# A change to a kernel

A Trainium2 kernel in raw Bass. Each change is traced through the code before it is run; then its result is given, and at the end why.

## The inputs

From the reference program:

~~~python
D_MODEL = 1024
BATCH = 1
SEQ = 1024
DEPTH = 1
DEC_BATCH = 8
DEC_SEQ = 4
PAST_LEN = 1024
PAGE_SIZE = 128
MIX_WIDTH = D_MODEL
GLA_WIDTH = MIX_WIDTH // 2
GLA_HEADS = 4
GLA_DV = GLA_WIDTH // GLA_HEADS
GLA_DK = GLA_DV // 2
GLA_KEY = GLA_HEADS * GLA_DK
GLA_GATE_RANK = 16
GLA_GATE_TAU = 16.0
GLA_CHUNK = 64
DSA_WIDTH = MIX_WIDTH - GLA_WIDTH
DSA_HEADS = 8
DSA_HEAD_DIM = DSA_WIDTH // DSA_HEADS
DSA_KV_HEADS = 2
DSA_KV_WIDTH = DSA_KV_HEADS * DSA_HEAD_DIM
IDX_HEADS = 4
IDX_DIM = 64
TOPK_MAX = 256
Q_BLOCK = 128
N_GROUPS = 4
EXPERTS_PER_GROUP = 4
N_EXPERTS = N_GROUPS * EXPERTS_PER_GROUP
TOP_K_IN_GROUP = 2
D_EXPERT = 256
EPS = 1e-6
IN_SIZES = (GLA_KEY, GLA_KEY, GLA_WIDTH, GLA_GATE_RANK, GLA_WIDTH,
            DSA_WIDTH, DSA_KV_WIDTH, DSA_KV_WIDTH, IDX_HEADS * IDX_DIM, IDX_DIM, IDX_HEADS)
IN_TOTAL = sum(IN_SIZES)
kernel_name = "hymba_gla_dsa_hmoe_adaln_step"
_gather_rows = jax.vmap(lambda a, i: a[i])
~~~

The reference program's inputs, by name, type and shape:

~~~text
x_prompt: float32 [1, 1024, 1024]
x_sample: float32 [8, 4, 1024]
cache_k: float32 [1, 80, 128, 2, 64]
cache_v: float32 [1, 80, 128, 2, 64]
cache_idx_k: float32 [1, 80, 128, 64]
state_gla: float32 [1, 8, 4, 64, 128]
page_table: int32 [8, 8]
c_prompt: float32 [1, 1024]
c_sample: float32 [8, 1024]
w_ada: float32 [1, 1024, 6144]
b_ada: float32 [1, 6144]
norm1_g: float32 [1, 1024]
w_in: float32 [1, 1024, 2644]
w_gla_gate2: float32 [1, 16, 256]
b_gla_gate: float32 [1, 256]
gla_norm_g: float32 [1, 128]
w_out: float32 [1, 1024, 1024]
norm2_g: float32 [1, 1024]
w_route_group: float32 [1, 1024, 4]
b_route_group: float32 [1, 4]
w_route_expert: float32 [1, 1024, 16]
b_route_expert: float32 [1, 16]
w_exp_gate: float32 [1, 16, 1024, 256]
w_exp_up: float32 [1, 16, 1024, 256]
w_exp_down: float32 [1, 16, 256, 1024]
final_norm_g: float32 [1024]
~~~

## The kernel

This version passes the check below. Parts that the changes do not touch are left out, as marked.

~~~python
from contextlib import ExitStack
import numpy as np
import concourse.bass as bass
from concourse import mybir
F32 = mybir.dt.float32
F16 = mybir.dt.float16
BF16 = mybir.dt.bfloat16
U16 = mybir.dt.uint16
I32 = mybir.dt.int32
ALU = mybir.AluOpType
ACT = mybir.ActivationFunctionType
AX = mybir.AxisListType
P = 128
# ... lines 14 to 18 left out
NS = NSEQ * DT
NT = SEQ // P
TILES = NT + 1
TOK = SEQ + NS
PAGES = 8
PAST = PAGES * P
LS = PAST + NS
# ... lines 26 to 31 left out
HD = 64
# ... lines 33 to 40 left out
assert BLOCKS == 4 * STREAM
# ... lines 42 to 49 left out
HIGH_BITS, LOW_BITS = 15, 16
# ... lines 51 to 56 left out
def constants():
# ... lines 58 to 61 left out
    parts = {
# ... lines 63 to 79 left out
        "low_bits": np.broadcast_to([2.0 ** (LOW_BITS - 1 - i) for i in range(LOW_BITS)], (P, LOW_BITS)),
# ... lines 81 to 83 left out
    place, at = {}, 0
# ... lines 85 to 88 left out
    bits = np.broadcast_to(np.array([1 << (30 - i) for i in range(HIGH_BITS)] + [BLK - 1, -BLK], np.int32), (P, HIGH_BITS + 2))
    return np.ascontiguousarray(table), place, np.ascontiguousarray(bits)
def projections():
    jobs = [("tm_dsa", i, 0) for i in range(TILES)]
    jobs += [("iq", m, c) for m in range(2) for c in range(2)]
    jobs += [("iq_samp", 0, 0)]
    first = len(jobs)
    jobs += [("glr", 0, c) for c in range(3)]
    jobs += [("gate", m, c) for m in range(2) for c in range(3)]
    jobs += [("gqk_part", 0, 0)] + [("gqk", m, c) for m in range(4) for c in range(3)]
    jobs += [("gv", 0, 0), ("gv_part", 0, 0)] + [("gv", i, 0) for i in range(1, TILES)]
    second = len(jobs)
    for i in range(TILES):
        jobs += [("gr", i, 0)] + [("dq", i - GQ, 0)] * (GQ <= i < 2 * GQ) + [("gr_part", 0, 0)] * (i == NT - 1)
    third = len(jobs)
    jobs += [("dq_part", 0, 0), ("dq", 0, 1)]
    jobs += [("dq", m, 2) for m in range(4)]
    jobs += [("dq", m, 1) for m in range(1, 4)]
    return jobs, first, second, third
INDEX_JOBS = [(i, s0, min(512, P * (i + 1) - s0)) for i in range(TOPK // P, NT) for s0 in range(0, P * (i + 1), 512)]
class Own:
    def __init__(self, engine, sem):
        self.engine, self.sem, self.n = engine, sem, 0
    def did(self, instruction):
        instruction.then_inc(self.sem, 1)
        self.n += 1
        return self.n
    def wait(self, n=None):
        self.engine.wait_ge(self.sem, self.n if n is None else n)
def hybrid_decoder_step(nc, place, a, a_out):
    jobs, first_gla, first_gr, first_dq = projections()
    n_jobs = len(jobs)
    job_of = {j: n for n, j in enumerate(jobs)}
    first_gqk = job_of["gqk_part", 0, 0]
    n_gqk = job_of["gv", 0, 0] - first_gqk
# ... lines 124 to 126 left out
    with ExitStack() as ctx:
        def sb(name, shape, dt=F32):
            return ctx.enter_context(nc.sbuf_tensor(name, shape, dt))
        def sem(name):
            return ctx.enter_context(nc.semaphore(name))
        def sems(name, n):
            return [sem(f"{name}{i}") for i in range(n)]
        n_const = sum(w for _, w in place.values())
        const = sb("const", [P, n_const])
# ... lines 136 to 138 left out
        bits = sb("bits", [P, HIGH_BITS + 2], I32)
        pages = sb("pages", [1, NSEQ * PAGES], I32)
        c_t = sb("c_t", [P, KT, QUAD])
        w_glr = sb("w_glr", [P, KT, QUAD])
        b_gate = sb("b_gate", [P, 2])
        gla_g = sb("gla_g", [P, 1])
        ss = sb("ss", [P, TILES])
        rstd = sb("rstd", [P, TILES])
        norm1_t = sb("norm1_t", [P, KT])
        shift1_t = sb("shift1_t", [P, KT, 1 + NSEQ])
        gain1_t = sb("gain1_t", [P, KT, 1 + NSEQ])
        iw = sb("iw", [P, TILES, GQ])
        ik_twice = sb("ik_twice", [P, 2, 2, HD])
        marks = sb("marks", [P, 2, LS], U16)
        REP, HT, W, KS, G = 0, 7168, 15616, 23808, 38208
        END = G + 10944
        mem = sb("mem", [P, END])
        def at(offset, *shape, r=P):
            n = int(np.prod(shape))
            assert offset + n <= END
            v = mem[0:r, offset:offset + n]
            if len(shape) == 1:
                return v
            names = "abcd"[:len(shape)]
            return v.rearrange(f"p ({' '.join(names)}) -> p {' '.join(names)}",
                               **{names[i]: shape[i] for i in range(1, len(shape))})
# ... lines 165 to 167 left out
        ada_m1 = at(KS + 6004, ADA_C)
# ... lines 169 to 172 left out
        dkv = at(KS, TILES, 256)
        dk_t = at(KS + 2304, TOK)
        ik_t = at(KS + 3360, TOK)
        iq_t = at(KS + 4416, 2, TOK)
        ik_rows = at(KS + 6528, TILES, HD)
        glr_t = at(KS + 7104, TOK)
        w_g2 = at(KS + 8160, 256)
        samp_part = at(KS + 7616, GW)
        out_part = at(G + 7168, 2, GW)
        MASK = KS + 8416
        mask_at = [MASK + P * (i * (i + 1) // 2) for i in range(TILES)]
        score = [at(mask_at[i], P * (i + 1)) for i in range(NT)] + [at(mask_at[NT], LS)]
        assert mask_at[NT] + LS <= G
        width_before = {i: sum(P * (k + 1) for k in range(2, i)) for i in range(2, TILES)}
        n_halves = width_before[NT] + LS
        assert KS + 3360 + n_halves // 2 <= KS + 6528
        halves = mem[:, KS + 3360:KS + 3360 + n_halves // 2].bitcast(U16)
        relu_out = at(G, GQ, 512)
        ik_seq_t = at(G + 2048, 2, PAST)
        relu_samp = at(G + 4096, 2, LS)
# ... lines 193 to 255 left out
        s_out_a = sem("s_stored_keys")
# ... lines 257 to 260 left out
        s_top = sem("s_topk_steps")
# ... lines 262 to 265 left out
        inter_rows = at(KS + 7104, 2, 2 * DV)
# ... lines 267 to 273 left out
        p_samp = at(G + 4224, 2, LS)
        dq_samp = at(REP + 6848, NSEQ, 32)
        attn_samp = at(REP, GQ * NS, r=NS)
        far_pages = at(KS + 3360, RING, PAGES, P)
        p_samp_t = at(REP + 2048, 2, PAGES + 1, P)
        GROUP_BLOCKS = NT + 1
        prob = [at(G + 4224, GQ, GROUP_BLOCKS * P), at(KS + 3360, GQ, GROUP_BLOCKS * P)]
# ... lines 281 to 289 left out
        assert KS <= X1
# ... lines 291 to 333 left out
        assert X_SLOT + 2 * D <= G
        slot_i = sb("slot_i", [P, 2 * TILES], I32)
        expert_i = sb("expert_i", [1, 2, STEPS], I32)
        is_new_i = sb("is_new_i", [1, 2, STEPS], I32)
# ... lines 338 to 341 left out
        ids_i = sb("ids_i", [P, STEPS], I32)
# ... lines 343 to 352 left out
        assert 2 * TILES * D <= X1
# ... lines 354 to 356 left out
        y_sq = at(G + 3584, D)
        top_t = sb("top_t", [P, 7], I32)
        top_try = sb("top_try", [P, 7], I32)
        top_keep = sb("top_keep", [P, 7], I32)
        top_keep_f = sb("top_keep_f", [P, 7])
        top_low = sb("top_low", [P, 7])
        top_try_low = sb("top_try_low", [P, 7])
        top_count = sb("top_count", [P, 7])
# ... lines 365 to 370 stand in the diff
        a_sum = sb("a_sum", [P, NT, 8])
        a_inv = at(G + 10368, 2 * NT * GQ)
# ... lines 373 to 378 stand in the diff
        s_o_samp = sem("s_o_samp")
        s_w_out_loaded = sem("s_w_out_loaded")
        s_o_samp_kept = sem("s_o_samp_kept")
        s_w_route_loaded = sem("s_w_route_loaded")
        s_x1 = sem("s_x1")
        s_experts_known = sem("s_experts_known")
        s_h2_turned = sem("s_h2_turned")
        s_h2 = sem("s_h2")
# ... lines 387 to 469 left out
        turns = [(k, slot, b) for k, (pair, n) in enumerate(groups) for slot in range(2) for b in range(pair[slot] + 1)]
        assert len(turns) == GROUP_BLOCKS * len(groups)
        def unit_of(u):
            k, slot, g, n = units[u]
            (hi, lo), half = groups[k]
            at_c = 0 if slot == 0 else P * (hi + 1)
            i = (hi, lo)[slot]
            return i, 2 * half + g, n, prob[k % 2][:, 2 * n + g, at_c:at_c + P * (i + 1)]
# ... lines 478 to 484 stand in the diff
        w_ada = a["w_ada"][0].rearrange("(k p) c -> k p c", p=P)
        w_in = a["w_in"][0].rearrange("(k p) c -> p k c", p=P)
        def find_pages(engine, b):
            return [engine.value_load(pages[0:1, b * PAGES + p:b * PAGES + p + 1], min_val=0, max_val=a["cache_k"].shape[1] - 1)
                    for p in range(PAGES)]
        def load_pages(engine, b, found, name, to, loaded):
            cache = a[name][0]
            for p, page in enumerate(found[b]):
                rows_of_page = cache[bass.ds(page, 1)]
                rows_of_page = rows_of_page.rearrange("a p d -> (a p) d" if len(rows_of_page.shape) == 3 else "a p n d -> (a p) (n d)")
                engine.dma_start(to[b][:, p, :] if to is ik_pages else to[:, b % RING, p, :], rows_of_page).then_inc(loaded[b % RING], 16)
        @block.sync
        def _(sp):
# ... lines 498 to 543 left out
            for n in range(2):
                sp.dma_start(state_in[:, :, n, :], a["state_gla"][0, :, 2 * n:2 * n + 2, :, :].rearrange("b a k v -> (a k) b v")).then_inc(s_st_in, 16)
            sp.wait_ge(s_proj, first_gr)
            for n in range(2):
                for g in range(GQ):
                    sp.dma_start(w_slot[1][:, :, (2 * g + n) * HD:(2 * g + n + 1) * HD],
                                 w_in[:, :, C_DQ + (GQ * n + g) * HD:C_DQ + (GQ * n + g + 1) * HD]).then_inc(s_w[1], 16)
            sp.wait_ge(s_proj, job_of["gr", NT, 0] + 1)
# ... lines 552 to 557 stand in the diff
            for b in (b for b in range(NSEQ) if b % RING < RING - 1):
                sp.wait_ge(s_k_pages_turned, b + 1)
                if b < RING:
                    load_pages(nc.sync, b, found, "cache_v", near_pages, s_kp)
                else:
                    load_pages(nc.sync, b, found, "cache_v", far_pages, s_far)
            sp.wait_ge(s_v_pages_used, 2)
            sp.dma_start(w_out[:, 0:4, :], a["w_out"][0, 0:GW, :].rearrange("(k p) c -> p k c", p=P)).then_inc(s_w_out_loaded, 16)
# ... lines 566 to 580 left out
            def load_gate_up(j, half, e, needed):
                for n, name in enumerate(("w_exp_gate", "w_exp_up")):
# ... lines 583 to 622 left out
        def _(pool):
# ... lines 624 to 643 left out
            pool.sem_inc(s_iw_spread, 1)
            key_rows = lambda t: a_out[t].rearrange("o s g p n d -> (o s g p) (n d)").rearrange("(g p) c -> p g c", p=P)
            pool.dma_start(key_rows("k_prompt"), dkv[:, 0:NT, 0:P]).then_inc(s_out_a, 16)
            pool.dma_start(key_rows("v_prompt"), dkv[:, 0:NT, P:2 * P]).then_inc(s_out_a, 16)
            pool.dma_start(a_out["idx_k_prompt"].rearrange("o s g p d -> (o s g p) d").rearrange("(g p) c -> p g c", p=P),
                           ik_rows[:, 0:NT, :]).then_inc(s_out_a, 16)
            pool.dma_start(a_out["k_sample"].rearrange("o b t n d -> (o b t) (n d)"), dkv[0:NS, NT, 0:P]).then_inc(s_out_a, 16)
            pool.dma_start(a_out["v_sample"].rearrange("o b t n d -> (o b t) (n d)"), dkv[0:NS, NT, P:2 * P]).then_inc(s_out_a, 16)
            pool.dma_start(a_out["idx_k_sample"].rearrange("o b t d -> (o b t) d"), ik_rows[0:NS, NT, :]).then_inc(s_out_a, 16)
# ... lines 653 to 661 left out
            pool.sem_inc(s_pool_prepared, 1)
# ... lines 663 to 679 left out
                                          K("seq_row", NS)[:, b:b + 1], None, ALU.mult)
            last.then_inc(s_own_rows, 1)
            pool.wait_ge(s_state, NT)
            for j in range(2):
                pool.dma_start(a_out["gla_state_prompt"][0, 0, 2 * j:2 * j + 2].rearrange("a k v -> (a k) v"), state[:, j, :]).then_inc(s_states_out, 16)
            pool.wait_ge(s_state_samp, 1)
            for j in range(2):
                pool.dma_start(a_out["gla_state_sample"][0, :, 2 * j:2 * j + 2].rearrange("b a k v -> (a k) b v"), state_in[:, :, j, :]).then_inc(s_states_out, 16)
# ... lines 688 to 693 stand in the diff
            pool.wait_ge(s_evac, job_of["dq", 3, 2] + 1)
            own.did(pool.memset(dq_samp[:, :], 0.0))
            own.wait()
            for n in range(2):
                for g in range(GQ):
                    head = (n * GQ + g) * DT
                    last = pool.tensor_copy(dq_samp[n * HD:(n + 1) * HD, :, head:head + DT],
# ... lines 701 to 744 left out
            for i in range(TILES):
                r = rows(i)
                for n, y in enumerate((y_a, y_b)):
                    at_pair = slot_i[0:r, n * TILES + i:n * TILES + i + 1]
                    pool.indirect_dma_start(y[0:r, i, :], None, y_of_slot, bass.IndirectOffsetOnAxis(at_pair, axis=0)).then_inc(s_yp[(i + 1) // 2], 16)
            pool.wait_ge(s_out_a, 16 * 6)
            pool.wait_ge(s_states_out, 64)
        @block.tensor
        def _(pe):
# ... lines 754 to 787 left out
            def project(n):
                kind, i, c = jobs[n]
# ... lines 790 to 816 left out
                elif kind in ("tm_dsa", "gv", "gr"):
                    parts = {"tm_dsa": [(w_dsa, 0, 256, 0), (w_dsa, C_IK - C_DKV, HD + GQ, 256)],
                             "gv": [(w_slot[1], 0, 512, 0)], "gr": [(w_slot[0], 0, 512, 0)]}[kind]
                    for w, c0, width, to in parts:
                        for k in range(KT):
                            mm = pe.matmul(bank[0:rows(i), to:to + width], h_t[:, k, cols(i)], w[:, k, c0:c0 + width],
# ... lines 823 to 866 left out
            def index_job(job):
                i, s0, width = INDEX_JOBS[job]
                for h in range(GQ):
# ... lines 870 to 873 left out
                    pe.matmul(psum[:, 4 + h, 0:width], iq_t[half, h // 2, cols(i)], ik_t[half, s0:s0 + width],
# ... lines 875 to 924 left out
            for c, (t0, n_t) in enumerate(TOKEN_CHUNKS):
# ... lines 926 to 930 left out
            for n in range(first_gla, first_gqk):
                project(n)
            for j in range(n_gqk):
                project(first_gqk + j)
                for n_pass, k in slices[j * len(slices) // n_gqk:(j + 1) * len(slices) // n_gqk]:
                    ada_products(ada_ring1, n_pass, k)
            for n in range(first_gqk + n_gqk, first_gr):
# ... lines 938 to 1067 left out
            for half in range(2):
# ... lines 1069 to 1073 left out
                pe.matmul(psum[:, half, 0:NS], visible, score[NT][0:NS, PAST:LS], start=False, stop=True).then_inc(s_samp_scores, 1)
            for half in range(2):
# ... lines 1076 to 1078 left out
                t = pe.transpose(psum[0:NS, 2 + half, 0:P], p_samp[:, half, PAST:LS], ident)
                t.then_inc(s_p_samp_turned, 1)
            def score_pair(u):
                i, g, _, _ = unit_of(u)
                _, slot, second, _ = units[u]
# ... lines 1084 to 1138 left out
            for m, (k, slot, b) in enumerate(turns):
# ... lines 1140 to 1267 left out
        def _(act):
            own = Own(act, s_own_act)
            copy = ACT.Copy
# ... lines 1271 to 1274 left out
            act.activation(norm1_t[:, :], c_turned[:, :, 1 + NSEQ], copy)
            act.wait_ge(s_ss, 1)
            act.activation(c_t[:, :, 0:1 + NSEQ], c_turned[:, :, 0:1 + NSEQ], copy).then_inc(s_ct, 1)
            def keep_ada(n_pass, m):
# ... lines 1279 to 1281 left out
                act.activation(m, psum[:, (2, 2, 3)[n_pass], :], copy).then_inc(s_ada_m, 1)
            act.wait_ge(s_const, 48)
            act.wait_ge(s_ss, 2)
            for g in range(TILES // 3):
                act.wait_ge(s_x[g], 48)
                own.wait()
                for i in range(3 * g, 3 * g + 3):
                    own.did(act.activation(x_sq[0:rows(i), i % 3, :], x_in[i][0:rows(i), :], ACT.Square, accum_out=ss[0:rows(i), i:i + 1]))
                own.wait()
                at_g = slice(3 * g, 3 * g + 3)
                own.did(act.activation(rstd[:, at_g], ss[:, at_g], ACT.Ln, scale=1.0 / D, bias=K("eps")))
                own.wait()
                act.activation(rstd[:, at_g], rstd[:, at_g], ACT.Exp, scale=-0.5).then_inc(s_rstd, 1)
# ... lines 1295 to 1297 left out
            for k in range(MOD_DVE, KT):
                last = act.activation(h_t[:, k, 0:SEQ], h_t[:, k, 0:SEQ], ACT.Identity, scale=gain1_t[:, k, 0:1], bias=shift1_t[:, k, 0:1])
            last.then_inc(s_h_t, 1)
            def keep(n):
                kind, i, c = jobs[n]
# ... lines 1303 to 1306 left out
                if kind == "tm_dsa":
                    if i >= 2:
                        act.wait_ge(s_k_tp, i - 1)
                    act.activation(dkv[0:r, i, :], bank[0:r, 0:256], copy)
                    act.activation(ik_rows[0:r, i, :], bank[0:r, 256:256 + HD], copy)
                    act.activation(iw[0:r, i, :], bank[0:r, 256 + HD:256 + HD + GQ], copy, scale=GQ ** -0.5)
                    k = act.activation(ik_twice[0:r, i % 2, :, :], bank[0:r, 256:256 + HD].unsqueeze(1).to_broadcast([r, 2, HD]), copy)
                elif kind == "iq":
                    k = act.activation(iq_t[:, i, t0:t0 + n_t], bank[:, 0:n_t], copy)
                elif kind == "iq_samp":
                    k = act.activation(iq_twice, bank[0:NS, 0:GQ * HD].rearrange("p (h d) -> p h d", h=GQ).unsqueeze(2).to_broadcast([NS, GQ, 2, HD]), copy)
                elif kind == "gqk":
                    if i < 2:
                        k = act.activation(gq_t[:, i, t0:t0 + n_t], bank[:, 0:n_t], copy, scale=DK ** -0.5)
                    else:
                        k = act.activation(gk_t[:, i - 2, t0:t0 + n_t], bank[:, 0:n_t], copy)
                elif kind == "glr":
                    k = act.activation(glr_t[:, t0:t0 + n_t], bank[:, 0:n_t], copy)
                elif kind.endswith("_part"):
                    k = act.activation(samp_part, bank, copy)
                elif kind == "gate":
                    k = act.activation(b_t[:, i, t0:t0 + n_t], bank[:, 0:n_t], ACT.Identity, bias=b_gate[:, i:i + 1])
                elif kind == "gv":
                    k = act.activation(gv[0:r, i, :], bank[0:r, :], copy)
# ... lines 1331 to 1334 left out
                elif kind == "dq":
                    k = act.activation(dq_t[:, i, t0:t0 + n_t], bank[:, 0:n_t], copy, scale=-(HD ** -0.5))
                k.then_inc(s_evac, 1)
            def keep_keys(i):
                act.wait_ge(s_k_tp, i + 1)
                r = rows(i)
                act.activation(dk_t[:, cols(i)], psum[:, 2 + i % 2, 0:r], copy)
                act.activation(ik_t[:, cols(i)], psum[:, 2 + i % 2, P:P + r], copy).then_inc(s_k_t, 1)
# ... lines 1343 to 1349 left out
            def relu_job(job):
                i, s0, width = INDEX_JOBS[job]
                for h in range(GQ):
# ... lines 1353 to 1356 left out
                    act.activation(relu_out[:, h, 0:width], psum[:, 4 + h, 0:width], ACT.Relu, scale=HD ** -0.5).then_inc(s_relu, 1)
            def keep_queries():
                act.wait_ge(s_ixs, IQ_TURNED)
                act.activation(iw_set, psum[:, 3, 0:2 * NS].rearrange("p (s t) -> p s t", s=2), copy)
                for h in range(GQ):
                    kept = act.activation(iq_own[:, :, h * DT:(h + 1) * DT], psum[:, 2, h * NS:(h + 1) * NS].rearrange("p (b t) -> p b t", b=NSEQ), copy)
                kept.then_inc(s_ixs_relu, 1)
            def relu_own():
                act.wait_ge(s_ixs, OWN_LOGITS)
                act.activation(relu_samp[:, :, PAST:LS], psum[:, 3, 2 * NS:4 * NS].rearrange("p (s t) -> p s t", s=2), ACT.Relu,
                               scale=HD ** -0.5).then_inc(s_ixs_relu, 1)
            def keep_ik(pair):
                if pair == 2:
                    act.wait_ge(s_ixs, SET_LOGITS)
                for c in range(2):
                    act.wait_ge(s_ikp_used, 2 * pair + c + 1)
                    act.activation(ik_seq_t[:, pair % 2, c * 512:(c + 1) * 512], psum[:, 2 + c, :], copy).then_inc(s_iks_t, 1)
            def relu_set(of_set):
                act.wait_ge(s_ixs, SET_LOGITS + of_set)
                act.activation(relu_samp[:, of_set, 0:PAST].rearrange("p (c n) -> p c n", c=2), psum[:, 0:2, :], ACT.Relu,
                               scale=HD ** -0.5).then_inc(s_ixs_relu, 1)
            sample_steps = [keep_queries, relu_own, lambda: keep_ik(0), lambda: keep_ik(1), lambda: relu_set(0),
                            lambda: keep_ik(2), lambda: keep_ik(3), lambda: relu_set(1)]
            for job in range(len(INDEX_JOBS)):
                relu_job(job)
                if job < len(sample_steps):
# ... lines 1383 to 1388 stand in the diff
            n = own.did(act.activation(tmp_t, b_t, ACT.Abs))
            own.wait(n)
            n = own.did(act.activation(tmp_t, tmp_t, ACT.Exp, scale=-1.0))
            own.wait(n)
# ... lines 1393 to 1398 stand in the diff
            act.activation(e_last, sums[:, :, :, P - 1], ACT.Exp, scale=1 / TAU)
            act.activation(e_seq, tmp_t[:, :, SEQ + DT - 1:TOK:DT], ACT.Exp, scale=1 / TAU)
# ... lines 1401 to 1406 stand in the diff
            own.wait(n)
            act.sem_inc(s_gate_act, 1)
# ... lines 1409 to 1417 stand in the diff
                own.wait(squared[i])
                act.activation(rstd_g[0:r, i, :], ss_g[0:r, i, :], ACT.Sqrt, scale=1.0 / DV, bias=K("eps", r)).then_inc(s_rstd_g, 1)
            for c in range(TILES):
                r = rows(c)
                act.wait_ge(s_gla_k_turned, c + 1)
                if c >= 2:
                    act.wait_ge(s_kv, c - 1)
                act.activation(k_rows[0:r, c % 2, :, :], psum[0:r, 4, 0:2 * P].rearrange("p (j k) -> p j k", j=2), copy).then_inc(s_gla_k_kept, 1)
# ... lines 1426 to 1430 left out
                if c == NT:
                    act.wait_ge(s_inter, 1)
                    act.activation(inter_rows.rearrange("p s v -> p (s v)"), psum[:, 3, :], copy).then_inc(s_inter_kept, 1)
                act.wait_ge(s_o, c + 1)
                act.wait_ge(s_kv, c + 1)
                if c >= 1:
                    own.wait(squared[-1])
                for h in range(H_GLA):
                    n = own.did(act.activation(squares[0:r, h * DV:(h + 1) * DV], psum[0:r, 5 + c % 2, h * DV:(h + 1) * DV], ACT.Square, accum_out=ss_g[0:r, c, h:h + 1]))
                squared.append(n)
# ... lines 1441 to 1447 stand in the diff
            act.wait_ge(s_proj, n_jobs)
            for b in range(NSEQ):
                act.wait_ge(s_k_pages_turned, b + 1)
                if b >= SET:
                    act.wait_ge(s_k_seq_used, 1)
                turned = psum[:, 0:2, :] if b % 2 else psum[:, 2:4, :]
                act.activation(k_seq_t[:, b % SET, :].rearrange("p (c n) -> p c n", c=2), turned, copy).then_inc(s_k_seq_t, 1)
            def keep_mix_g(i):
                r = rows(i)
                act.wait_ge(s_mix_g_turned, i + 1)
                act.activation(mix_t[:, 0:4, cols(i)], psum[:, 2 + i % 2, 0:4 * r].rearrange("p (k t) -> p k t", k=4), copy,
                               scale=gla_g[:, 0:1]).then_inc(s_mix_g_t, 1)
# ... lines 1460 to 1462 left out
            for half in range(2):
                act.wait_ge(s_samp_min, half + 1)
                act.activation(p_samp[:, half, 0:PAST].rearrange("p (c s) -> p c s", c=2), psum[:, 4 + 2 * half:6 + 2 * half, :], ACT.Exp,
                               scale=-1.0, bias=p_min[:, half:half + 1], accum_out=p_sum[:, 2 * half:2 * half + 1])
                act.activation(p_samp[:, half, PAST:LS], psum[:, half, 0:NS], ACT.Exp,
                               scale=-1.0, bias=p_min[:, half:half + 1], accum_out=p_sum[:, 2 * half + 1:2 * half + 2]).then_inc(s_p_samp_exp, 1)
            act.wait_ge(s_states_out, 64)
            act.wait_ge(s_mix_g, TILES)
            for half in range(2):
                act.wait_ge(s_p_samp_turned, half + 1)
                act.activation(p_samp_t[:, half, 0:PAGES, :].rearrange("p (c k) r -> p c (k r)", c=2), psum[:, 4 + 2 * half:6 + 2 * half, :], copy)
                act.activation(p_samp_t[0:NS, half, PAGES, :], psum[0:NS, 2 + half, 0:P], copy).then_inc(s_p_samp_t, 1)
            act.wait_ge(s_p_inv, 1)
            for half in range(2):
                act.wait_ge(s_o_samp, half + 1)
                act.activation(o_samp[:, half, :], psum[:, 4 + 2 * half, 0:P], copy, scale=p_sum[:, 2 * half:2 * half + 1]).then_inc(s_o_samp_rows, 1)
            for half in range(2):
                act.wait_ge(s_v_pages_used, half + 1)
                for n in range(2):
                    of_head = psum[n * HD:(n + 1) * HD, 5 + 2 * half, 0:P].rearrange("p (b n g t) -> p n g b t", b=SET, n=2, g=GQ)[:, n]
                    at_tokens = slice(SEQ + half * SET * DT, SEQ + (half + 1) * SET * DT)
                    for g in range(GQ):
                        kept = act.activation(mix_t[n * HD:(n + 1) * HD, 4 + g, at_tokens].rearrange("p (b t) -> p b t", t=DT), of_head[:, g], copy)
            kept.then_inc(s_o_samp_kept, 1)
            def exponent(u):
# ... lines 1488 to 1490 left out
                act.activation(x, x, ACT.Exp, scale=-1.0, bias=a_min[:, i, head:head + 1],
                               accum_out=a_sum[:, i, head:head + 1]).then_inc(s_exp, 1)
            def keep_turned(m):
# ... lines 1494 to 1496 left out
                act.activation(prob_t[:, m % 3, :], psum[:, 4 + m % 2, :], copy).then_inc(s_turn_kept, 1)
            def keep_o(k, slot):
                pair, half = groups[k]
                act.wait_ge(s_weighed, GROUP_BLOCKS * k + (pair[0] + 1 if slot == 0 else GROUP_BLOCKS))
                act.activation(mix_t[:, 4 + 2 * half:6 + 2 * half, cols(pair[slot])],
                               psum[:, 6 + slot, 0:2 * P].rearrange("p (g t) -> p g t", g=2), copy).then_inc(s_o_prompt, 1)
            KEPT_AFTER = 2
            o_after = {GROUP_BLOCKS * k + (pair[0] if slot == 0 else GROUP_BLOCKS - 1) + KEPT_AFTER: (k, slot)
                       for k, (pair, n) in enumerate(groups) for slot in range(2)}
            for u in range(PER_GROUP):
                exponent(u)
            for m, (k, slot, b) in enumerate(turns):
                step = m % GROUP_BLOCKS
                keep_turned(m)
                if m == len(turns) - 5:
                    act.wait_ge(s_out_part, 1)
                    act.activation(out_part, psum[:, 2:4, :], copy).then_inc(s_out_part_kept, 1)
# ... lines 1514 to 1520 left out
            def square2(i):
                r = rows(i)
                act.wait_ge(s_x1, i + 1)
                n = own.did(act.activation(h2_sq[0:r, :], x1[0:r, i, :], ACT.Square, accum_out=ss[0:r, i:i + 1]))
                own.wait(n)
                act.activation(rstd[0:r, i:i + 1], ss[0:r, i:i + 1], ACT.Sqrt, scale=1.0 / D, bias=K("eps", r)).then_inc(s_rstd2, 1)
            def keep_h2(i):
# ... lines 1528 to 1531 left out
                act.activation(h2_t[:, i % 2, :, 0:r].rearrange("p (c k) t -> p c k t", c=2),
                               psum[:, 4:6, 0:4 * r].rearrange("p c (k t) -> p c k t", k=4), copy).then_inc(s_h2_t, 1)
            def keep_logits(i):
                r = rows(i)
                act.wait_ge(s_logits, i + 1)
                act.activation(logit[0:r, i, :], psum[0:r, 6, 0:20], copy).then_inc(s_logits_kept, 1)
# ... lines 1538 to 1548 left out
            act.activation(ids_i[:, :], psum[:, 2, 0:STEPS], copy).then_inc(s_ids_known, 1)
            def keep_x(j):
# ... lines 1551 to 1553 left out
                act.activation(x_slot_t[:, j % 2, :, :].rearrange("p (c k) t -> p c (k t)", c=2), psum[:, 0:2, :], copy).then_inc(s_x_slot_t, 1)
            keep_x(0)
            for j in range(STEPS):
# ... lines 1557 to 1563 left out
                if j == 0:
                    act.wait_ge(s_ids_turned, 2)
                    act.activation(weight_of.rearrange("p n j -> p (n j)"), psum[:, 5, 0:2 * STEPS], copy).then_inc(s_ids_known, 1)
# ... lines 1567 to 1569 left out
                act.activation(hid_t[:, u, :, :], psum[:, 4 + u, 0:2 * P].rearrange("p (m t) -> p m t", m=2), copy).then_inc(s_hid_t, 1)
            for i in range(TILES):
                r = rows(i)
                act.wait_ge(s_y_sum, i + 1)
                n = own.did(act.activation(y_sq[0:r, :], x1[0:r, i, :], ACT.Square, accum_out=y_ss[0:r, i:i + 1]))
                own.wait(n)
                act.activation(y_rstd[0:r, i:i + 1], y_ss[0:r, i:i + 1], ACT.Sqrt, scale=1.0 / D, bias=K("eps", r)).then_inc(s_y_rstd, 1)
        @block.vector
        def _(dve):
# ... lines 1579 to 1604 left out
            dve.sem_inc(s_mod1, 1)
# ... lines 1606 to 1614 left out
            for job, (i, s0, width) in enumerate(INDEX_JOBS):
                to = score[i][:, s0:s0 + width]
                for h in range(GQ):
# ... lines 1618 to 1620 left out
                    x, w = relu_out[:, h, 0:width], iw[:, i, h:h + 1]
                    if h == 0:
                        k = dve.tensor_scalar(to, x, w, None, ALU.mult)
                    else:
                        k = dve.scalar_tensor_tensor(to, x, w, to, ALU.mult, ALU.add)
                    k.then_inc(s_ix_sum, 1)
                    n += 1
                if s0 + width == P * (i + 1):
                    dve.wait_ge(s_ix_sum, n)
# ... lines 1630 to 1635 stand in the diff
                    i, r, width = rowsets[j]
                    if step >= 2:
                        own.wait(start + step - 1)
                    own.did(dve.tensor_scalar(marks[0:r, j % 2, 0:width].bitcast(F16), score[i][0:r, 0:width], cuts[j], None,
                                              compare, ALU.add, accum_out=top_count[0:r, j:j + 1]))
            def choose_sign(sets):
                some = slice(sets[0], sets[-1] + 1)
                own.wait()
                count_above([0.0] * n_sets, ALU.is_ge, sets)
                own.wait()
                own.did(dve.tensor_scalar(top_sign[:, some], top_count[:, some], float(TOPK), None, ALU.is_ge))
                own.wait()
                for j in sets:
                    width = rowsets[j][2]
                    own.did(dve.tensor_scalar(top_want[:, j:j + 1], top_sign[:, j:j + 1], float(TOPK - (width - TOPK + 1)),
                                              float(width - TOPK + 1), ALU.mult, ALU.add))
# ... lines 1652 to 1654 left out
                for j in sets:
                    i, r, width = rowsets[j]
                    own.did(dve.tensor_scalar(score[i][0:r, 0:width], score[i][0:r, 0:width], top_sign[0:r, j:j + 1], None, ALU.mult))
            own.did(dve.memset(top_count[:, :], 0.0))
            own.did(dve.memset(top_t[:, :], 0))
            dve.wait_ge(s_score, NT - 2)
            choose_sign(range(n_sets - 1))
            dve.wait_ge(s_ixs_sum, 1)
            own.did(dve.tensor_copy(score[NT][0:NS, 0:512], psum[0:NS, 4, :]))
            own.did(dve.tensor_copy(score[NT][0:NS, 512:PAST], psum[0:NS, 5, :]))
            dve.tensor_tensor(score[NT][0:NS, PAST:LS], psum[0:NS, 7, 0:NS], K("samp_hidden", NS), ALU.subtract).then_inc(s_score, 1)
            dve.wait_ge(s_score, NT - 2 + 1)
            choose_sign(range(n_sets - 1, n_sets))
            own.wait()
            high = [halves[0:r, width_before[i]:width_before[i] + width].bitcast(BF16) for i, r, width in rowsets]
            low = [halves[0:r, width_before[i]:width_before[i] + width] for i, r, width in rowsets]
            for j, (i, r, width) in enumerate(rowsets):
# ... lines 1672 to 1683 stand in the diff
                    dve.wait_ge(s_top, bit * steps + 1)
# ... lines 1685 to 1697 stand in the diff
                dve.wait_ge(s_pool_prepared, 1)
                n = own.did(dve.scalar_tensor_tensor(b_t.rearrange("p j t -> p (j t)"), b_t.rearrange("p j t -> p (j t)"), 0.0,
                                                     tmp_t.rearrange("p j t -> p (j t)"), ALU.min, ALU.subtract))
                own.wait(n)
                for j in range(2):
                    n = own.did(dve.tensor_tensor_scan(tmp_t[:, j, :], reset16[:, :], b_t[:, j, :], 0.0, ALU.mult, ALU.add))
                own.wait(n)
                sums = tmp_t[:, :, 0:SEQ].rearrange("p j (c t) -> p j c t", t=P)
# ... lines 1706 to 1710 left out
                n = own.did(dve.tensor_copy(b_t[:, :, SEQ:TOK], tmp_t[:, :, SEQ:TOK]))
                own.wait(n)
                dve.wait_ge(s_gate_act, GATE_ENDS)
                dve.sem_inc(s_gate_dve, 1)
            BITS_BEFORE_GATES = 3
            seek_high(0, BITS_BEFORE_GATES)
            centre_gates()
# ... lines 1718 to 1723 stand in the diff
                if j >= 2:
                    own.wait(joined[j - 2])
                else:
                    joined = []
                own.did(dve.scalar_tensor_tensor(mark, high[j], cut, own_low, ALU.is_equal, ALU.mult))
                own.wait()
# ... lines 1730 to 1739 stand in the diff
                    low_bit = K("low_bits")[:, bass.ds(bit, 1)].to_broadcast([P, n_sets])
                    at_0 = bit * low_steps + base
                    dve.wait_ge(s_top, at_0)
# ... lines 1743 to 1753 stand in the diff
            dve.tensor_tensor(gq_t, gq_t, tmp_t, ALU.mult).then_inc(s_gate_dve, 1)
            dve.wait_ge(s_gate_act, EXP_K)
            dve.tensor_tensor(gk_t, gk_t, b_t, ALU.mult).then_inc(s_gate_dve, 1)
            dve.wait_ge(s_pool_prepared, 2)
            def mix_gla(i):
                r = rows(i)
                o = gv[0:r, i, :].rearrange("p (h v) -> p h v", h=H_GLA)
# ... lines 1761 to 1768 left out
            for c in range(TILES):
# ... lines 1770 to 1784 left out
                if c < NT:
                    seek_low(c * LOW_BITS // NT, (c + 1) * LOW_BITS // NT)
# ... lines 1787 to 1794 left out
                else:
                    mix_gla(c - 1)
                    dve.wait_ge(s_o, TILES)
                    for q, bank in enumerate((2, 3, 4, 7)):
                        s2 = state_in[:, 2 * q:2 * q + 2, :, :].rearrange("p b j v -> p (b j v)")
                        n = own.did(dve.tensor_tensor(s2, s2, psum[:, bank, :], ALU.add))
                    own.wait(n)
                    for j in range(2):
                        s2 = dve.tensor_tensor(state_in[:, :, j, :], state_in[:, :, j, :], e_seq[:, j, :].unsqueeze(2).to_broadcast([P, NSEQ, DV]), ALU.mult)
                    s2.then_inc(s_state_samp, 1)
# ... lines 1805 to 1810 stand in the diff
            own.did(dve.tensor_scalar(top_keep_f[:, :], top_t[:, :].bitcast(F32), 2.0 ** -126, None, ALU.is_ge))
            own.wait()
            own.did(dve.tensor_tensor(top_cut[:, :], top_t[:, :].bitcast(F32), top_keep_f[:, :], ALU.mult))
            own.wait()
            own.did(dve.tensor_tensor(top_cut[:, :], top_cut[:, :], top_sign[:, :], ALU.mult))
            for j, (i, r, width) in enumerate(rowsets):
                own.did(dve.tensor_scalar(score[i][0:r, 0:width], score[i][0:r, 0:width], top_sign[0:r, j:j + 1], None, ALU.mult))
            own.wait()
            count_above([top_cut[0:r, j:j + 1] for j, (i, r, width) in enumerate(rowsets)], ALU.is_gt)
            own.wait()
            own.did(dve.tensor_scalar(top_want[:, :], top_count[:, :], -1.0, float(TOPK), ALU.mult, ALU.add))
            for j, (i, r, width) in enumerate(rowsets):
                x, cut = score[i][0:r, 0:width], top_cut[0:r, j:j + 1]
                mark, run = marks[0:r, 0, 0:width].bitcast(F16), marks[0:r, 1, 0:width].bitcast(F16)
# ... lines 1825 to 1830 left out
                own.did(dve.scalar_tensor_tensor(mark, run, top_want[0:r, j:j + 1], mark, ALU.is_le, ALU.mult))
# ... lines 1832 to 1846 left out
            def mask_and_min(u):
                i, g, n, x = unit_of(u)
                k = units[u][0]
                width = P * (i + 1)
# ... lines 1851 to 1856 left out
                banks = psum[:, score_bank(u):score_bank(u) + (width + 511) // 512, :].rearrange("p c s -> p (c s)")[:, 0:width]
# ... lines 1858 to 1876 left out
            dve.wait_ge(s_out_a, 16 * 6)
# ... lines 1878 to 1883 left out
            def gate_add(i):
# ... lines 1885 to 1889 left out
                dve.sem_inc(s_x1_summed, 1)
# ... lines 1891 to 1912 left out
            def over(x, *shape):
                for _ in range(len(shape) + 1 - len(x.shape)):
# ... lines 1915 to 1939 left out
            dve.sem_inc(s_groups_centred, 1)
            dve.wait_ge(s_ranks, 1)
            step(dve.tensor_scalar(blocks_i, psum[:, 1, 0:NE], float(BLK - 1), None, ALU.add))
            step(dve.tensor_tensor(blocks_i, blocks_i, bits[:, HIGH_BITS + 1:HIGH_BITS + 2].to_broadcast([P, NE]), ALU.bitwise_and))
# ... lines 1944 to 1946 left out
            dve.tensor_scalar(ended[0:BLOCKS, :], blocks_end[0:BLOCKS, :], K("block_col", BLOCKS)[:, 0:1], None,
                              ALU.is_le, ALU.add, accum_out=expert_col[0:BLOCKS, :]).then_inc(s_routed, 1)
# ... lines 1949 to 1954 left out
            step(dve.tensor_tensor(pair_low_i, pair_low_i, bits[:, HIGH_BITS:HIGH_BITS + 1].to_broadcast([P, 2 * TILES]), ALU.bitwise_and))
# ... lines 1956 to 1965 left out
            dve.sem_inc(s_slots_marked, 1)
            dve.wait_ge(s_ranks, 3)
            blocks = expert_f.rearrange("p h j -> p (h j)")
            step(dve.tensor_scalar(blocks[0:1, :], psum[0:1, 3, 0:BLOCKS], float(NE - 1), None, ALU.min))
# ... lines 1970 to 1972 left out
            dve.sem_inc(s_experts_known, 1)
# ... lines 1974 to 1981 left out
            dve.sem_inc(s_slots_marked, 1)
            step(dve.tensor_scalar(row_of_slot, pair_block, float(BLK * STREAM), None, ALU.is_ge))
            for n in (2, 3):
                step(dve.scalar_tensor_tensor(row_of_slot, pair_block, float(n * BLK * STREAM), row_of_slot, ALU.is_ge, ALU.add))
            step(dve.scalar_tensor_tensor(row_of_slot, row_of_slot, float(BLK - 4 * BLK * STREAM), pair_low, ALU.mult, ALU.add))
# ... lines 1987 to 2052 left out
~~~

## The check

Each version is built for the chip and then run in the instruction-level simulator with its race detector on. The run must end, and the outputs must be finite and agree with the reference within bounds. A version can fail by a data race, a semaphore race, a deadlock, NaN or inf, wrong values, a read of memory that it has not written, or a refusal by the build. The simulator fills memory that was never written with NaN and refuses most reads of bytes that still belong to an earlier tile.

## Change 1, to the kernel above

~~~diff
--- before.py
+++ after.py
@@ -365,6 +365,11 @@
         top_want = sb("top_want", [P, 7])
         top_sign = sb("top_sign", [P, 7])
         top_cut = sb("top_cut", [P, 7])
+        samp_shift = sb("samp_shift", [NS, 1])
+        samp_signs = sb("samp_signs", [NS, 1])
+        samp_keep = sb("samp_keep", [NS, 1])
+        samp_bound = sb("samp_bound", [NS, 1])
+        samp_found = sb("samp_found", [NS, 1])
         p_min = sb("p_min", [P, 4])
         p_sum = sb("p_sum", [P, 4])
         a_min = sb("a_min", [P, NT, 8])
@@ -373,6 +378,8 @@
         y_ss = at(G + 10816, TILES)
         y_rstd = at(G + 10832, TILES)
         s_k_pages_turned = sem("s_k_pages_turned")
+        s_samp_key = sem("s_samp_key")
+        s_samp_found = sem("s_samp_found")
         s_mix_g_t = sem("s_mix_g_t")
         s_v_pages_used = sem("s_v_pages_used")
         s_p_samp_turned = sem("s_p_samp_turned")
@@ -478,7 +485,7 @@
         def score_bank(u):
             k, slot, g, n = units[u]
             return 2 * n + (g if slot == 1 else 0)
-        TOP_STEPS = HIGH_BITS * (TILES - 2 + 5) + 1 + LOW_BITS * (TILES - 2 + 4)
+        TOP_STEPS = HIGH_BITS * (NT - 2 + 5) + 1 + LOW_BITS * (NT - 2 + 4)
         block = ctx.enter_context(nc.Block())
         rows_of = lambda ap: ap.rearrange("a b d -> (a b) d")
         x_dram = lambda i: a["x_prompt"][0, i * P:(i + 1) * P, :] if i < NT else rows_of(a["x_sample"])
@@ -552,6 +559,7 @@
             for b in range(RING - 1):
                 load_pages(nc.sync, b, found, "cache_k", near_pages, s_kp)
             sp.wait_ge(s_top, TOP_STEPS)
+            sp.wait_ge(s_samp_found, 2)
             sp.wait_ge(s_ada_stored[1], 64)
             for b in range(RING, NSEQ - 1):
                 load_pages(nc.sync, b, found, "cache_k", far_pages, s_far)
@@ -688,6 +696,7 @@
             pool.wait_ge(s_proj, job_of["gr", NT, 0] + 1)
             load_pages(nc.gpsimd, RING - 1, found, "cache_k", near_pages, s_kp)
             pool.wait_ge(s_top, TOP_STEPS)
+            pool.wait_ge(s_samp_found, 2)
             pool.wait_ge(s_out_a, 16 * 6)
             pool.wait_ge(s_ada_stored[1], 64)
             load_pages(nc.gpsimd, NSEQ - 1, found, "cache_k", far_pages, s_far)
@@ -1383,6 +1392,25 @@
                     sample_steps[job]()
             act.wait_ge(s_ix_sum, GQ * len(INDEX_JOBS))
             first_gv = job_of["gv", 0, 0]
+            samp_at = sum(P * (i + 1) for i in range(2, NT))
+            samp_keys = halves[0:NS, samp_at:samp_at + LS]
+            samp_marks = at(KS + 6528, LS // 2, r=NS).bitcast(BF16)
+            def samp_bit(phase, i):
+                n_bits = (HIGH_BITS, LOW_BITS)[phase]
+                if i == 0:
+                    act.wait_ge(s_samp_key, phase + 1)
+                    if phase == 0:
+                        act.wait_ge(s_out_a, 16 * 6)
+                own.wait(own.did(act.activation(samp_marks, samp_keys, ACT.Sign, bias=samp_shift[:, 0:1], accum_out=samp_signs[:, 0:1])))
+                own.wait(own.did(act.activation(samp_keep[:, :], samp_signs[:, :], ACT.Sign, bias=samp_bound[:, 0:1])))
+                if i + 1 < n_bits:
+                    own.wait(own.did(act.activation(samp_shift[:, :], samp_keep[:, :], ACT.Identity, scale=-2.0 ** (n_bits - 2 - i),
+                                                    bias=samp_shift[:, 0:1])))
+                else:
+                    own.wait(own.did(act.activation(samp_keep[:, :], samp_keep[:, :], copy, scale=0.5)))
+                    act.activation(samp_found[:, :], samp_shift[:, :], ACT.Identity, scale=-1.0, bias=samp_keep[:, 0:1]).then_inc(s_samp_found, 1)
+            samp_bits = [(phase, i) for phase, n_bits in enumerate((HIGH_BITS, LOW_BITS)) for i in range(n_bits)]
+            samp_next = iter(samp_bits)
             for n in range(first_gla, first_gqk):
                 keep(n)
             act.wait_ge(s_evac, first_gqk)
@@ -1393,6 +1421,8 @@
             act.activation(tmp_t, tmp_t, ACT.Ln, bias=K("one")).then_inc(s_gate_act, 1)
             for n in range(first_gqk, first_gqk + 5):
                 keep(n)
+                if n >= first_gqk + 2:
+                    samp_bit(*next(samp_next))
             act.wait_ge(s_gate_dve, GATE_SUMS)
             sums = tmp_t[:, :, 0:SEQ].rearrange("p j (c t) -> p j c t", t=P)
             act.activation(e_mid, sums[:, :, :, P // 2 - 1], ACT.Exp, scale=1 / TAU)
@@ -1401,6 +1431,7 @@
             act.activation(e_rest, e_rest, ACT.Exp, scale=1 / TAU).then_inc(s_gate_act, 1)
             for n in range(first_gqk + 5, first_gqk + 7):
                 keep(n)
+                samp_bit(*next(samp_next))
             act.wait_ge(s_gate_dve, GATE_CENTRED)
             act.activation(tmp_t, b_t, ACT.Exp, scale=1 / TAU).then_inc(s_gate_act, 1)
             n = own.did(act.activation(b_t, b_t, ACT.Exp, scale=-1 / TAU))
@@ -1409,9 +1440,14 @@
             keep_ada(1, ada_m1)
             for n in range(first_gqk + 7, first_gv + 1):
                 keep(n)
+                if n < first_gv:
+                    for _ in range(1 if jobs[n][2] == 2 else 2):
+                        samp_bit(*next(samp_next))
             keep_ada(2, ada_m1)
             for n in range(first_gv + 1, first_gr):
                 keep(n)
+                if n >= first_gr - 7:
+                    samp_bit(*next(samp_next))
             squared = []
             def rstd_gla(i):
                 r = rows(i)
@@ -1441,7 +1477,11 @@
                 act.activation(gv[0:r, c, :], psum[0:r, 5 + c % 2, :], copy).then_inc(s_o_kept, 1)
                 if c >= 1:
                     rstd_gla(c - 1)
+                if c < NT:
+                    for _ in range(2 if c == 0 else 1):
+                        samp_bit(*next(samp_next))
             rstd_gla(TILES - 1)
+            assert next(samp_next, None) is None
             act.wait_ge(s_own_rows, 1)
             for n in range(first_dq, n_jobs):
                 keep(n)
@@ -1630,6 +1670,7 @@
                     dve.tensor_tensor(score[i][:, i * P:], score[i][:, i * P:], K("future"), ALU.subtract).then_inc(s_score, 1)
             rowsets = [(i, P, P * (i + 1)) for i in range(2, NT)] + [(NT, NS, LS)]
             n_sets = len(rowsets)
+            n_tiles = n_sets - 1
             def count_above(cuts, compare, sets=range(n_sets)):
                 start = own.n
                 for step, j in enumerate(sets):
@@ -1672,12 +1713,16 @@
                 own.did(dve.tensor_copy(high[j], score[i][0:r, 0:width].bitcast(BF16)[:, 1:2 * width:2]))
             own.wait()
             def count_halves(base, values, cuts):
-                for j, (i, r, width) in enumerate(rowsets):
+                for j, (i, r, width) in enumerate(rowsets[:n_tiles]):
                     if j >= 2:
                         dve.wait_ge(s_top, base + j - 1)
                     dve.tensor_scalar(marks[0:r, j % 2, 0:width].bitcast(values[j].dtype), values[j], cuts[0:r, j:j + 1], None,
                                       ALU.is_ge, ALU.add, accum_out=top_count[0:r, j:j + 1]).then_inc(s_top, 1)
-            steps = n_sets + 5
+            own.did(dve.tensor_scalar(samp_bound[:, :], top_want[0:NS, n_tiles:n_sets], -2.0, float(LS + 1), ALU.mult, ALU.add))
+            own.did(dve.memset(samp_shift[:, :], 0.5 - 2.0 ** (HIGH_BITS - 1)))
+            own.wait()
+            dve.sem_inc(s_samp_key, 1)
+            steps = n_tiles + 5
             dve.tensor_copy(top_try[:, :], top_t[:, :]).then_inc(s_top, 1)
             def seek_high(first, last):
                 with dve.Fori(first, last) as bit:
@@ -1685,13 +1730,13 @@
                     dve.tensor_tensor(top_try[:, :], top_t[:, :], bits[:, bass.ds(bit, 1)].to_broadcast([P, n_sets]), ALU.bitwise_or).then_inc(s_top, 1)
                     dve.wait_ge(s_top, bit * steps + 2)
                     count_halves(bit * steps + 2, high, top_try[:, :].bitcast(F32))
-                    dve.wait_ge(s_top, bit * steps + 2 + n_sets)
+                    dve.wait_ge(s_top, bit * steps + 2 + n_tiles)
                     dve.tensor_tensor(top_keep_f[:, :], top_count[:, :], top_want[:, :], ALU.is_ge).then_inc(s_top, 1)
-                    dve.wait_ge(s_top, bit * steps + 3 + n_sets)
+                    dve.wait_ge(s_top, bit * steps + 3 + n_tiles)
                     dve.tensor_scalar(top_keep[:, :], top_keep_f[:, :], -1.0, None, ALU.mult).then_inc(s_top, 1)
-                    dve.wait_ge(s_top, bit * steps + 4 + n_sets)
+                    dve.wait_ge(s_top, bit * steps + 4 + n_tiles)
                     dve.tensor_tensor(top_try[:, :], top_try[:, :], top_keep[:, :], ALU.bitwise_and).then_inc(s_top, 1)
-                    dve.wait_ge(s_top, bit * steps + 5 + n_sets)
+                    dve.wait_ge(s_top, bit * steps + 5 + n_tiles)
                     dve.tensor_tensor(top_t[:, :], top_t[:, :], top_try[:, :], ALU.bitwise_or).then_inc(s_top, 1)
             def centre_gates():
                 dve.wait_ge(s_gate_act, SOFTPLUS)
@@ -1718,6 +1763,11 @@
             seek_high(BITS_BEFORE_GATES, HIGH_BITS)
             dve.wait_ge(s_top, HIGH_BITS * steps + 1)
             for j, (i, r, width) in enumerate(rowsets):
+                if j == n_tiles:
+                    dve.wait_ge(s_samp_found, 1)
+                    own.did(dve.tensor_scalar(top_t[0:NS, j:j + 1], samp_found[:, :], 65536.0, None, ALU.mult))
+                    own.did(dve.memset(samp_shift[:, :], 0.5 - 2.0 ** (LOW_BITS - 1)))
+                    own.wait()
                 cut = top_t[0:r, j:j + 1].bitcast(F32)
                 own_low = score[i][0:r, 0:width].bitcast(U16)[:, 0:2 * width:2]
                 mark = marks[0:r, j % 2, 0:width]
@@ -1730,10 +1780,12 @@
                 own.did(dve.tensor_scalar(low[j], high[j], cut, 65535.0, ALU.is_gt, ALU.mult))
                 own.wait()
                 joined.append(own.did(dve.tensor_tensor(low[j], low[j], mark, ALU.add)))
+            own.wait()
+            dve.sem_inc(s_samp_key, 1)
             own.did(dve.memset(top_low[:, :], 0.0))
             own.wait()
             base = HIGH_BITS * steps + 1
-            low_steps = n_sets + 4
+            low_steps = n_tiles + 4
             assert TOP_STEPS == LOW_BITS * low_steps + base
             def seek_low(first, last):
                 with dve.Fori(first, last) as bit:
@@ -1743,11 +1795,11 @@
                     dve.tensor_tensor(top_try_low[:, :], top_low[:, :], low_bit, ALU.add).then_inc(s_top, 1)
                     dve.wait_ge(s_top, at_0 + 1)
                     count_halves(at_0 + 1, low, top_try_low[:, :])
-                    dve.wait_ge(s_top, at_0 + 1 + n_sets)
+                    dve.wait_ge(s_top, at_0 + 1 + n_tiles)
                     dve.tensor_tensor(top_keep_f[:, :], top_count[:, :], top_want[:, :], ALU.is_ge).then_inc(s_top, 1)
-                    dve.wait_ge(s_top, at_0 + 2 + n_sets)
+                    dve.wait_ge(s_top, at_0 + 2 + n_tiles)
                     dve.tensor_tensor(top_keep_f[:, :], top_keep_f[:, :], low_bit, ALU.mult).then_inc(s_top, 1)
-                    dve.wait_ge(s_top, at_0 + 3 + n_sets)
+                    dve.wait_ge(s_top, at_0 + 3 + n_tiles)
                     dve.tensor_tensor(top_low[:, :], top_low[:, :], top_keep_f[:, :], ALU.add).then_inc(s_top, 1)
             dve.wait_ge(s_evac, first_gqk + n_gqk)
             dve.wait_ge(s_gate_act, EXP_Q)
@@ -1805,6 +1857,9 @@
             mix_gla(TILES - 1)
             dve.wait_ge(s_top, TOP_STEPS)
             own.did(dve.tensor_copy(top_try[:, :], top_low[:, :]))
+            own.wait()
+            dve.wait_ge(s_samp_found, 2)
+            own.did(dve.tensor_copy(top_try[0:NS, n_tiles:n_sets], samp_found[:, :]))
             own.wait()
             own.did(dve.tensor_tensor(top_t[:, :], top_t[:, :], top_try[:, :], ALU.bitwise_or))
             own.wait()
~~~

### Trace

1. The hunks in order.
- New SBUF `samp_shift`, `samp_signs`, `samp_keep`, `samp_bound`, `samp_found`, each [NS, 1].
- New semaphores `s_samp_key` and `s_samp_found`.
- `TOP_STEPS` counts NT-2 = 6 row sets, not 7.
- SP and Pool wait for `s_samp_found` 2 before loading `far_pages`.
- ACT gains `samp_bit` over `samp_keys` (a U16 view of `halves`) and `samp_marks` at KS+6528, called in six places.
- DVE's `count_halves` covers `rowsets[:n_tiles]`, and the step constants use `n_tiles`.
- DVE writes `samp_bound` and `samp_shift`, increments `s_samp_key` twice, and takes `samp_found` into column 6 of `top_t`, then of `top_try`.

2. Sizes. NSEQ = 8 and DT = 4, so NS = 32 and LS = 1056. `samp_at` = 128·(3+…+8) = 4224, which equals `width_before[NT]`. `halves` holds 4224+1056 = 5280 U16, or 2640 words, KS+3360 to KS+6000. `samp_marks` takes 528 words, KS+6528 to KS+7056. `ik_rows` is KS+6528 to KS+7104, so the marks stay inside it and below `glr_t` at KS+7104. The new buffers hold 20 bytes of data a partition.

3. Is `ik_rows` still being stored when the marks overwrite it? `act.wait_ge(s_out_a, 16 * 6)` stands before the first mark write. Pool issues exactly six DMAs on `s_out_a`, so 96 means that all have landed; the Trainium skill's DMA page says that only the full increment shows this. Closed. Later users of this area, `far_pages` from KS+3360 and `prob[1]`, come behind `s_samp_found` 2: SP and Pool wait for it, and DVE waits for it before its final cut.

4. Step counts. A high round is 1 + 1 + 6 + 3 = 11 increments = `n_tiles + 5`. A low round is 1 + 6 + 3 = 10 = `n_tiles + 4`. The total is 15·11 + 1 + 16·10 = 326, and `TOP_STEPS` is 15·(6+5) + 1 + 16·(6+4) = 326. Closed.

5. Calls of `samp_bit`. The gqk jobs with their part are 13. Indices 2, 3, 4 give three calls and 5, 6 give two. Indices 7 to 12 have c = 0,1,2,0,1,2 and give 2+2+1+2+2+1 = 10. That is 15, the whole of phase 0. The gv jobs from `first_gr - 7` give 7, and the GLA loop gives 2 + 7 = 9, together 16. The assert holds.

6. Can ACT and DVE wait on each other? ACT's first call waits for `s_samp_key` 1, which DVE raises before `seek_high(0, 3)`. ACT has already raised the softplus increment by then. `centre_gates` needs the gate increments, which ACT issues between calls that wait for nothing more. DVE then waits for `s_samp_found` 1, due at gqk index 12, after `GATE_CENTRED`. DVE raises `s_samp_key` 2 before its `EXP_Q` wait, and ACT reads it during gv. The last call is at c = 7, ahead of `s_own_rows`. No cycle appears in the printed lines.

7. Shared small buffers. DVE's second `memset(samp_shift…)` follows `dve.wait_ge(s_samp_found, 1)`, attached to ACT's last reader of it. ACT's second write of `samp_found` follows `s_samp_key` 2, after DVE's read and `own.wait`. DVE overwrites `low[6]` only after ACT finished reading the high keys. `samp_bound` is written before `own.wait()` and `sem_inc`. On ACT each dependent step has `own.wait(own.did(...))`. Ordered.

8. Search arithmetic. With bias 0.5 - try, no integer key gives zero. The sum is 2·count - 1056. Adding `samp_bound` = 1057 - 2·want gives 2(count - want) + 1, positive when count ≥ want. Bit 0 has try = 2^14. A keep makes shift fall by 2^13, a refusal makes it rise by 2^13. At the end `samp_found` = try - 0.5 ± 0.5, that is try or try - 1. This is right for keys from 0 to 32767.

9. Do the keys lie in that range? `high[j]` receives the upper BF16 half of each score, sign bit included. The removed count compared `high` as BF16 with `top_try` as F32, so a negative score was never counted. ACT instead reads `samp_keys = halves[0:NS, …]`, which is U16. A negative score there is at least 32768.
Could the scores all be nonnegative? They sum ReLU outputs weighted by `iw`, a plain projection with no sign limit. `choose_sign` multiplies by `top_sign` and the code later multiplies again to restore `score`, so nothing printed clamps it. `K("samp_hidden")` is also subtracted from the own columns. The left-out lines 1652 to 1654 cannot clamp usefully: the copy to `high` comes straight from the unclamped `score` at the end.

10. Follow a sample row with sign +1, want = 256, and about 500 negative scores of 1056. For try = 16384 the U16 count is at least 500, so the sum is at least -56. The bound is 1057 - 512 = 545, so `samp_keep` = +1. The same holds at 24576, 28672 and every later try up to 32767, since all negative keys exceed each. `samp_found` becomes 32767. A row with fewer negatives has its count inflated by that number and so too high a cut.

11. Consequence. DVE writes `top_t[0:NS, 6]` = 32767·65536 = 0x7FFF0000 as int32. `cut` bitcasts it to F32, which is a NaN. `is_gt` and `is_equal` against it give 0, so all low keys are 0 and the low search finds 0. At the end `top_t` is still 0x7FFF0000. `top_keep_f` is 0, and `top_cut` = NaN·0 = NaN, then NaN times sign. The old search could not reach this, since no score satisfies such a try.

12. After that, `is_gt` against `top_cut` selects nothing for the row, so if the run went on, the sample's selected keys would be wrong too, possibly with finite outputs.

13. Column 6 elsewhere. `top_count[:, 6]` keeps the sign count, so DVE's `top_t` and `top_low` columns hold junk, but rows 0:NS are replaced by `samp_found`. Rows 32 and up are not used by the sample set. Harmless.

14. Ranking: the printed synchronisation closes. The signed BF16 halves read as U16 are a certain fault for ordinary data with mixed signs. It first shows as a NaN in the cut of the sample rows. Wrong finite values are the second possibility, should the intermediate NaN go unremarked. The forecast is NaN on the way.

Verdict before the run: it produces NaN or inf (chance of passing: 10 in 100).

### Result

The version produced NaN or inf.

~~~text
NonfiniteError: top_t has 15 nan elements, 46.875%
~~~

## Trying a fix

Steps 9 to 11 found this. The 32 elements (15 is 46.875% of them) match the `cut` read of `top_t[0:NS, 6]`. The repair must rank negative high keys below every try, yet leave low keys unsigned. A signed view for phase 0 alone alters no data that DVE shares.

~~~diff
--- before.py
+++ after.py
@@ -1394,5 +1394,6 @@
             first_gv = job_of["gv", 0, 0]
             samp_at = sum(P * (i + 1) for i in range(2, NT))
-            samp_keys = halves[0:NS, samp_at:samp_at + LS]
+            samp_low_keys = halves[0:NS, samp_at:samp_at + LS]
+            samp_keys = (samp_low_keys.bitcast(mybir.dt.int16), samp_low_keys)
             samp_marks = at(KS + 6528, LS // 2, r=NS).bitcast(BF16)
             def samp_bit(phase, i):
@@ -1402,5 +1403,5 @@
                     if phase == 0:
                         act.wait_ge(s_out_a, 16 * 6)
-                own.wait(own.did(act.activation(samp_marks, samp_keys, ACT.Sign, bias=samp_shift[:, 0:1], accum_out=samp_signs[:, 0:1])))
+                own.wait(own.did(act.activation(samp_marks, samp_keys[phase], ACT.Sign, bias=samp_shift[:, 0:1], accum_out=samp_signs[:, 0:1])))
                 own.wait(own.did(act.activation(samp_keep[:, :], samp_signs[:, :], ACT.Sign, bias=samp_bound[:, 0:1])))
                 if i + 1 < n_bits:
~~~

Read as signed, a negative score lies below zero, so Sign gives -1 for every try of at least 1, as the BF16 comparison refused it. Nonnegative keys keep their values, and low keys keep the range 0 to 65535. No byte, count or wait changes. What remains is whether the 16-bit signed type builds as an ACT input, and whether a second fault in the low phase or in the ordering was hidden. Chance of passing: 84 in 100.

The patched version passed the check.

The run confirms that the signed 16-bit view builds as an ACT input and that the outputs then agree with the reference within bounds; the patched version was not run on a chip. The patch cures the fault. It adds no wait and gives up no overlap or part of the change. The printed code shows no other place that needs the signed view.

## Why change 1 failed

The rule follows from the code: the dtype of the view must place every negative score below every positive try. The removed count did so, because it compared `high` as BF16 with the try as F32, where a negative score never met a positive try. Phase 1 needs the unsigned view, since its keys run to 65535. No run on a chip is shown; by the code alone the inflated counts can give sample rows a cut that is too high or NaN, so the selected keys would likely be wrong there too.

The trace in hindsight. The forecast was right. Steps 9 to 11 decided it: the U16 view, the saturated search and the bitcast.

Two slips did not matter. Step 1 says `samp_bit` is "called in six places"; the code has five. Step 4 splits a high round as "1 + 1 + 6 + 3"; it is one try, six counts and four more, 1 + 6 + 4 = 11, so its total of 326 stands.

Step 10's "about 500 negative scores" was a guess; at least 256 suffices with sign +1. Rows first given sign 0 have `top_want` 801. If the left-out lines turn that 0 into -1, as is likely, they have fewer than 256 negatives after the flip and cannot saturate that way. Such rows, and rows of sign +1 with fewer than 256 negatives, would account for the 17 rows that hold no NaN.

Step 9 also reasoned about left-out lines. The two runs bear it out: with the signed view as the only difference, the NaN is gone, so negative keys were present.

To carry over. When a bitwise search over float halves is replaced by integer arithmetic on the same bytes, check whether the view is signed, and follow one negative value through every bit to the bitcast back.
